# A change to a kernel

A Trainium2 kernel in raw Bass. Each change is traced through the code before it is run; then its result is given, and at the end why.

## The inputs

From the reference program:

~~~python
D_MODEL = 1024
BATCH = 1
SEQ = 128
DEPTH = 2
DEC_BATCH = 1
DEC_SEQ = 512
PAST_LEN = 128
GRID_W = 64
GLA_HEADS = 4
GLA_DK = 128
GLA_DV = 256
GLA_LOWRANK = 16
GLA_TAU = 16.0
GLA_CHUNK = 64
FNET_GROUPS = 4
FNET_DG = 128
PEER_HEADS = 8
PEER_NKEYS = 128
PEER_DQ = 256
PEER_TOPK = 16
PEER_EXPERTS = PEER_NKEYS * PEER_NKEYS
PEER_BLOCK = 128
ROPE_THETA = 10000.0
EPS = 1e-6
QK_W = GLA_HEADS * GLA_DK
V_W = GLA_HEADS * GLA_DV
F_W = FNET_GROUPS * FNET_DG
IN_W = 2 * QK_W + 2 * V_W + 2 * GLA_LOWRANK + F_W + 2 * D_MODEL
kernel_name = "hybrid_gla_fnet_peer_diffusion_step"
_drawn_inputs = setup_inputs
def setup_inputs(seed: int = 0) -> dict:
    key = jax.random.key(seed)
    ks = jax.random.split(key, 24)
    f32 = jnp.float32
    nrm = lambda k, shape, s: jax.random.normal(k, shape, f32) * s
    D = D_MODEL
    return {
        "x_prompt": nrm(ks[0], (BATCH, SEQ, D), 1.0),
        "x_sample": nrm(ks[1], (DEC_BATCH, DEC_SEQ, D), 1.0),
        "state_gla": nrm(ks[2], (DEC_BATCH, DEPTH, 2, GLA_HEADS, GLA_DK, GLA_DV), 2.0),
        "c": nrm(ks[3], (DEC_BATCH, D), 1.0),
        "c_ctx": nrm(ks[4], (D,), 1.0),
        "w_mod": nrm(ks[5], (DEPTH, D, 6 * D), 0.5 * D ** -0.5),
        "b_mod": nrm(ks[6], (DEPTH, 6 * D), 0.02),
        "norm1": 1.0 + nrm(ks[7], (DEPTH, D), 0.02),
        "w_in": nrm(ks[8], (DEPTH, D, IN_W), D ** -0.5),
        "w_af": nrm(ks[9], (DEPTH, GLA_LOWRANK, QK_W), GLA_LOWRANK ** -0.5),
        "b_af": nrm(ks[10], (DEPTH, QK_W), 0.1),
        "w_ab": nrm(ks[11], (DEPTH, GLA_LOWRANK, QK_W), GLA_LOWRANK ** -0.5),
        "b_ab": nrm(ks[12], (DEPTH, QK_W), 0.1),
        "gla_norm": 1.0 + nrm(ks[13], (DEPTH, V_W), 0.02),
        "w_gla_out": nrm(ks[14], (DEPTH, V_W, D), V_W ** -0.5),
        "w_four_out": nrm(ks[15], (DEPTH, F_W, D), F_W ** -0.5),
        "w_out": nrm(ks[16], (DEPTH, D, D), D ** -0.5),
        "norm2": 1.0 + nrm(ks[17], (DEPTH, D), 0.02),
        "w_query": nrm(ks[18], (DEPTH, D, PEER_HEADS * PEER_DQ), D ** -0.5),
        "sub_keys": nrm(ks[19], (DEPTH, PEER_HEADS, 2, PEER_NKEYS, PEER_DQ // 2), (PEER_DQ // 2) ** -0.5),
        "expert_u": nrm(ks[20], (DEPTH, PEER_EXPERTS, D), D ** -0.5),
        "expert_v": nrm(ks[21], (DEPTH, PEER_EXPERTS, D), 1.0),
        "final_norm": 1.0 + nrm(ks[22], (D,), 0.02),
    }
def setup_inputs(seed=0):
    import zlib
    import numpy as np
    out = dict(_drawn_inputs(seed))
    spreads = {}
    factors = {'state_gla': 2.973, 'gla_norm': 3.782, 'final_norm': 2.822}
    for name, (base, spread) in spreads.items():
        noise = np.random.default_rng([zlib.crc32(name.encode()), seed]).standard_normal(out[name].shape)
        drawn = base * np.exp(spread * noise) if base else spread * noise
        out[name] = __import__('jax').numpy.asarray(drawn.astype(out[name].dtype))
    for name, factor in factors.items():
        out[name] = (out[name] * factor).astype(out[name].dtype)
    return out
~~~

## The kernel

This version passes the check below. Parts that the changes do not touch are left out, as marked.

~~~python
from contextlib import ExitStack
import concourse.bass as bass
import numpy as np
from concourse import mybir
F32 = mybir.dt.float32
F32R = mybir.dt.float32r
U32 = mybir.dt.uint32
ALU = mybir.AluOpType
ACT = mybir.ActivationFunctionType
AX_X = mybir.AxisListType.X
P = 128
D = 1024
KC = D // P
DEPTH = 2
TP, TS = 128, 512
T = TP + TS
NT = T // P
GRID_W = 64
HEADS, DV = 4, 256
# ... lines 20 to 25 left out
PH = 8
NKEYS = 128
TOPK = 16
WIDE, NARROW = 4, 4
NWIDE = WIDE * TOPK
NCAND = NWIDE + (TOPK - WIDE) * NARROW
# ... lines 32 to 39 stand in the diff
Q0, K0, V0 = 0, QK_W, 2 * QK_W
R0 = V0 + V_W
# ... lines 42 to 44 left out
ZF0 = ZG0 + D
C_ID, C_IOTA, C_ROT, C_COS, C_SIN = 0, 128, 256, 384, 896
C_MF, C_MB, C_RESET, C_CDSD = 1408, 1536, 1664, 2304
C_W = 2560
START = 32
SLOTS = 6
WCOLS = 256
MOD_B = 6 * D // (SLOTS * WCOLS)
OUT_SLOTS = [4, 5, 0, 1]
# ... lines 54 to 61 stand in the diff
    rot = np.zeros((128, 128))
    for base in (0, 64):
# ... lines 64 to 91 left out
def build(nc, x_prompt, x_sample, state_gla, c, c_ctx, w_mod, b_mod, norm1, w_in, w_af, b_af, w_ab, b_ab,
# ... lines 93 to 97 left out
    def place(name, shape, dt=F32, at=None):
        n = int(np.prod(shape[1:])) * 4
        off = cursor[0] if at is None else at[0]
        t = nc.alloc_sbuf_tensor_at(name, shape, dt, offset=off)
        nxt = (off + n + 31) & ~31
        if at is None:
            cursor[0] = nxt
        else:
            at[0] = nxt
        return t
    cst_at = cursor[0]
    cst = place("cst", [P, C_W])
    xT = place("xT", [P, KC, T])
    hL = place("hL", [P, KC, T], F32R, at=[cursor[0]])
    hT = place("hT", [P, KC, T])
# ... lines 113 to 115 left out
    lbase = place("lbase", [P, 1])
# ... lines 117 to 121 left out
    modT = place("modT", [P, 48, 2])
# ... lines 123 to 150 left out
    ring0 = nc.sbuf_usable_end - SLOTS * KC * WCOLS * 4 & ~31
# ... lines 152 to 157 left out
    slot = [place(f"slot{i}", [P, KC, WCOLS], at=rg) for i in range(SLOTS - 1)] + [last_slot]
# ... lines 159 to 175 left out
        n, at = (KC if i < 3 else GROUPS), ring0 + (i + 1) * KC * WCOLS * 4
# ... lines 177 to 182 left out
    for i, number in enumerate(OUT_SLOTS):
        at = ring0 + (number + 1) % SLOTS * KC * WCOLS * 4
        oraw.append(place(f"oraw{i}", [P, KC, P], at=[at]))
        owL.append(place(f"owL{i}", [P, KC, P], F32R, at=[at]))
        owH.append(place(f"owH{i}", [P, KC, P], F32R, at=[at + KC * P * 4]))
    sg.append(place("sg0", [P, T], at=[ring0 + 4 * KC * WCOLS * 4 + 2 * GROUPS * P * 4]))
# ... lines 189 to 223 stand in the diff
    ident = cst[:, C_ID:C_ID + 128]
    rotT = cst[:, C_ROT:C_ROT + 128]
    iota = cst[:, C_IOTA:C_IOTA + 128]
    cos, sin = cst[:, C_COS:C_COS + TS], cst[:, C_SIN:C_SIN + TS]
    mask = [cst[:, C_MF:C_MF + 128].bitcast(U32), cst[:, C_MB:C_MB + 128].bitcast(U32)]
    reset = cst[:, C_RESET:C_RESET + T]
    cdsd = cst[:, C_CDSD:C_CDSD + 256]
    with ExitStack() as ctx:
        pair = [ctx.enter_context(nc.psum_tensor(f"pair{i}", [P, D], F32)) for i in range(4)]
        ps = [pair[i // 2][:, (i % 2) * 512:(i % 2 + 1) * 512] for i in range(8)]
        semaphores = []
        def sem(name):
            semaphores.append(ctx.enter_context(nc.semaphore(name)))
            return semaphores[-1]
        def pool_load(name):
            return ctx.enter_context(nc.semaphore(name))
# ... lines 240 to 246 stand in the diff
        s_set = sem("constants_set")
# ... lines 248 to 261 left out
        s_zm, s_ym, s_ze, s_mg, s_out, s_x1 = (sem("z_mm"), sem("y_mm"), sem("z_exp"), sem("merged"), sem("out_mm"),
# ... lines 263 to 267 left out
        s_ms, s_owh, s_owl = sem("merged_split"), sem("w_out_high"), sem("w_out_low")
# ... lines 269 to 276 stand in the diff
                                            sem("diagonals_ready"))
        s_pv, s_on2, s_ot, s_xu, s_x2 = (sem("v_rows_added"), sem("expert_out_copied"), sem("expert_out_turned"),
# ... lines 279 to 281 left out
        s_mr, s_mt, s_scf = sem("mod_row_copied"), sem("mod_turned"), sem("scores_used")
        s_passed = sem("waits_passed")
        def hold(eng, semaphore, value):
            eng.wait_ge(semaphore, value)
            eng.sem_inc(s_passed, 1)
        for n, semaphore in enumerate(semaphores):
# ... lines 288 to 290 left out
        ZC, OC = KC, KC
        def wcols_at(w, l, c0):
            return w[l][:, bass.ds(c0, WCOLS)].rearrange("(c p) n -> p c n", p=P)
# ... lines 294 to 296 left out
        def _(sp):
# ... lines 298 to 300 left out
            sp.dma_start(xnat[:, 1:NT, :], x_sample[0].rearrange("(t p) d -> p t d", p=P)).then_inc(s_x, 16)
# ... lines 302 to 308 stand in the diff
                        sp.dma_start(slot[s][:, :, :], wcols_at(w_mod, l, b * (SLOTS * WCOLS) + s * WCOLS)).then_inc(s_slot[s], 16)
                hold(sp, s_mod, l * (MOD_B * SLOTS) + MOD_B * SLOTS + START)
                with sp.Fori(0, HEADS) as h:
                    it = l * HEADS + h
                    hold(sp, s_qk, it + START)
                    sp.dma_start(slot[0][:, :, 0:P], w_in[l][:, bass.ds(h * P + Q0, P)].rearrange("(c p) n -> p c n", p=P)).then_inc(s_slot[0], 16)
                    sp.dma_start(slot[0][:, :, P:2 * P], w_in[l][:, bass.ds(h * P + K0, P)].rearrange("(c p) n -> p c n", p=P)).then_inc(s_slot[0], 16)
                    hold(sp, s_vm, it + START)
                    sp.dma_start(slot[1][:, :, :], wcols_at(w_in, l, h * DV + V0)).then_inc(s_slot[1], 16)
                    hold(sp, s_rm, it + START)
                    sp.dma_start(slot[2][:, :, :], wcols_at(w_in, l, h * DV + R0)).then_inc(s_slot[2], 16)
                    hold(sp, s_um, it + START)
                    sp.dma_start(slot[3][:, :, 0:P], w_in[l][:, bass.ds(h * P + U0, P)].rearrange("(c p) n -> p c n", p=P)).then_inc(s_slot[3], 16)
# ... lines 322 to 326 left out
                with sp.Fori(0, ZC) as z:
                    n = l * ZC + z
                    for i in range(4):
                        hold(sp, s_part[i], n + START)
                        w, c0 = ((w_in, ZG0), (w_in, ZF0), (w_gla_out, 0), (w_four_out, 0))[i]
                        sp.dma_start(wraw[i][:, :, :], w[l][:, bass.ds(z * P + c0, P)].rearrange("(c p) n -> p c n", p=P)).then_inc(s_slot[i], 16)
                hold(sp, s_f1, (l + 1) * (2 * NT) + START)
                for chunk in range(OC):
                    i = chunk % 4
                    if chunk >= 4:
                        hold(sp, s_out, l * OC + (chunk - 3) + START)
# ... lines 338 to 347 stand in the diff
            hold(sp, s_y, 32 + START)
        @block.gpsimd
        def _(pool):
# ... lines 351 to 353 left out
            with pool.Fori(0, DEPTH) as l:
# ... lines 355 to 364 left out
                with pool.Fori(0, HEADS) as h:
                    it = l * HEADS + h
                    hold(pool, s_gate, it + START)
                    pool.dma_start(wab[0:LOWRANK, 0, :], w_af[l][:, bass.ds(h * P, P)]).then_inc(s_wab, 16)
                    pool.dma_start(wab[LOWRANK:2 * LOWRANK, 1, :], w_ab[l][:, bass.ds(h * P, P)]).then_inc(s_wab, 16)
                    hold(pool, s_om, it * 3 + START)
# ... lines 371 to 418 stand in the diff
                return pe.matmul(out, lhsT, rhs, start=first, stop=last)
            def both(big, small, lhsT, rhs, first, last):
                mm(big, lhsT, rhs[:, TP:T], first, last)
                return mm(small, lhsT, rhs[:, 0:TP], first, last)
            HALF = T // 2
            halves = [slice(0, HALF), slice(HALF, T)]
# ... lines 425 to 439 left out
            pe.transpose(ps[7][:, 0:24], rows0[:, :], ident[0:24, 0:24]).then_inc(s_rowsT, 1)
# ... lines 441 to 452 left out
            with pe.Fori(0, DEPTH) as l:
# ... lines 454 to 497 left out
                def head(h, more):
# ... lines 499 to 530 left out
                    for d in range(2):
                        for t in range(NT):
                            dst = ps[5][:, d * P:(d + 1) * P] if t == 0 else ps[4 + 2 * d][:, (t - 1) * P:t * P]
                            tt = slice(t * P, (t + 1) * P)
# ... lines 535 to 547 left out
                    for t in range(NT):
                        bank, at = 4 + t // 2, (t % 2) * DV
# ... lines 550 to 599 left out
                with pe.Fori(0, ZC) as z:
                    n = l * ZC + z
                    for i in range(4):
# ... lines 603 to 605 left out
                        elif i == 2:
                            pe.wait_ge(s_mg, n + START)
# ... lines 608 to 615 left out
                for chunk in range(OC):
                    i = chunk % 4
                    pe.wait_ge(s_owl, l * OC + chunk + 1 + START)
                    if chunk >= 4:
                        pe.wait_ge(s_x1, l * OC + (chunk - 3) + START)
                    for k in range(KC):
                        if chunk == 0 and k == 0:
                            pe.wait_ge(s_ze, l * ZC + ZC + START)
# ... lines 624 to 626 left out
                        last = three(2 * i, owH[i][:, k, :], owL[i][:, k, :], mH[:, k, :], mL[:, k, :], k == 0, k == KC - 1)
# ... lines 628 to 692 stand in the diff
            for t in range(NT):
# ... lines 694 to 702 left out
        def _(act):
            def af(out, in_, fn, **kw):
                return nc.scalar.activation(out, in_, fn, **kw)
# ... lines 706 to 711 left out
            def squares(before, chunk_ready=None, after_chunk=None):
                for k in range(KC):
                    if chunk_ready is not None:
                        act.wait_ge(chunk_ready[0], chunk_ready[1] + k + 1 + START)
                    af(hT[:, k, :], xT[:, k, :], ACT.Square).then_inc(s_sq, 1)
# ... lines 717 to 725 left out
            with act.Fori(0, DEPTH) as l:
# ... lines 727 to 804 left out
                def gates(z, more):
# ... lines 806 to 809 left out
                    act.wait_ge(s_mg, n + START)
# ... lines 811 to 828 left out
                gates(ZC - 1, False)
                def high_out(chunk):
                    if chunk < OC:
                        i = chunk % 4
                        act.wait_ge(s_slot[OUT_SLOTS[i]], 16 * (fills_before(OUT_SLOTS[i], l) + OUT_FILLS[i] + chunk // 4 + 1) + START)
                        af(owH[i][:, :, :], oraw[i][:, :, :], ACT.Copy).then_inc(s_owh, 1)
# ... lines 835 to 871 stand in the diff
                        act.wait_ge(s_pv, l * (NT * PICKS) + (n - 1) * GS + START)
# ... lines 873 to 881 stand in the diff
        def _(dve):
            v = nc.vector
            tt, ts, stt = v.tensor_tensor, v.tensor_scalar, v.scalar_tensor_tensor
            def normalise(which):
                for k in which:
                    tt(hT[:, k, :], xT[:, k, :], rs[:, :], ALU.mult)
# ... lines 888 to 907 left out
            for i in range(2 * NT):
                dve.wait_ge(s_xt, i + 1 + START)
                t, j = i // 2, i % 2
                v.tensor_copy(xT[:, 4 * j:4 * j + 4, t * P:(t + 1) * P], ps[j][:, :].rearrange("p (a n) -> p a n", a=4)).then_inc(s_xc, 1)
# ... lines 912 to 920 left out
            with dve.Fori(0, DEPTH) as l:
# ... lines 922 to 1035 left out
                def merge(z, more):
# ... lines 1037 to 1056 left out
                    tt(mT[:, bass.ds(z, 1), :].rearrange("p a n -> p (a n)"), sg[0][:, :], sg[1][:, :], ALU.add).then_inc(s_mg, 1)
# ... lines 1058 to 1069 left out
                tt(mL[:, KC - 1, :], mT[:, KC - 1, :], mH[:, KC - 1, :].bitcast(F32), ALU.subtract).then_inc(s_ms, 1)
                for chunk in range(2, 4):
                    low_out(chunk)
                for chunk in range(OC):
                    dve.wait_ge(s_out, l * OC + chunk + 1 + START)
                    bank = 2 * (chunk % 4)
                    for a, lo, hi in ((0, 0, TP), (1, TP, T // 2), (1, T // 2, T)):
                        part = ps[bank][:, lo:hi] if hi <= T // 2 else ps[bank + 1][:, 0:T // 2]
                        last = stt(xT[:, chunk, lo:hi], part, modT[:, 16 + chunk, a:a + 1], xT[:, chunk, lo:hi], ALU.mult, ALU.add)
                    last.then_inc(s_x1, 1)
# ... lines 1080 to 1130 stand in the diff
                    dve.drain()
                    for s in range(2):
# ... lines 1133 to 1197 stand in the diff
            for i in range(2 * NT):
                dve.wait_ge(s_yt, i + 1 + START)
                t, j = i // 2, i % 2
                v.tensor_copy(ynat[:, t, j * 512:(j + 1) * 512], ps[4 + j][:, :]).then_inc(s_yc, 1)
def fills_before(s, l):
    return l * FILLS[s]
# ... lines 1204 to 1233 left out
~~~

## The check

Each version is built for the chip and then run in the instruction-level simulator with its race detector on. The run must end, and the outputs must be finite and agree with the reference within bounds. A version can fail by a data race, a semaphore race, a deadlock, NaN or inf, wrong values, a read of memory that it has not written, or a refusal by the build. The simulator fills memory that was never written with NaN and refuses most reads of bytes that still belong to an earlier tile.

## Change 1, to the kernel above

~~~diff
--- before.py
+++ after.py
@@ -32,8 +32,12 @@
 EXPERTS = NKEYS * NKEYS
 PICKS = PH * TOPK
 GS = 8
+HALF_G = PICKS // (2 * GS)
 NG = PICKS // GS
-U_RING, V_RING = 16, 16
+U_RING, V_RING = 8, 8
+HH = PH // 2
+UNITS = 2 * NT
+Q_GROUPS = {0: 0, 1: 1, 3: 2, 4: 3, 6: 4, 8: 5, 10: 6, 11: 7}
 EPS = 1e-6
 ROPE_THETA = 10000.0
 LOWEST = -3.0e38
@@ -54,8 +58,9 @@
 HEAD_FILLS = MOD_B
 MERGE_FILLS = [HEAD_FILLS + 2 * HEADS] + 3 * [HEAD_FILLS + HEADS]
 OUT_FILLS = [MOD_B, MOD_B, MERGE_FILLS[0] + KC, MERGE_FILLS[1] + KC]
-QUERY_FILLS = OUT_FILLS[2] + 2
-FILLS = [QUERY_FILLS + PH, OUT_FILLS[3] + 2, MERGE_FILLS[2] + KC, MERGE_FILLS[3] + KC, MOD_B + 2, MOD_B + 2]
+QUERY_SLOTS = [2, 3]
+QUERY_FILLS = [MERGE_FILLS[i] + KC for i in QUERY_SLOTS]
+FILLS = [OUT_FILLS[2] + 2, OUT_FILLS[3] + 2, QUERY_FILLS[0] + PH, QUERY_FILLS[1] + PH, MOD_B + 2, MOD_B + 2]
 def constants():
     c = np.zeros((P, C_W), np.float32)
     c[:, C_ID:C_ID + 128] = np.eye(128)
@@ -189,35 +194,38 @@
     sg.append(place("sg1", [P, T], at=[uT_at]))
     assert uT_at + T * 4 <= ring0
     p = [base]
-    wsel = place("wsel", [P, 3, NT, P], at=p)
+    wts = place("wts", [P, NT, P], at=p)
     idx = place("idx", [P, NT, P], U32, at=p)
-    pq = [p[0]]
-    qryT = place("qryT", [P, 2, T], at=pq)
-    skey = place("skey", [P, 2, P], at=pq)
-    skT = place("skT", [P, 2, P], at=pq)
-    sc = place("sc", [P, NT, 2, P], at=pq)
-    top = place("top", [P, NT, 2, TOPK], at=pq)
-    ti = place("ti", [P, NT, 2, TOPK], U32, at=pq)
-    tif = place("tif", [P, 2, NT, TOPK], at=pq)
-    cand = place("cand", [P, NT, NCAND], at=pq)
-    best = place("best", [P, NT, TOPK], at=pq)
-    sel = place("sel", [P, NT, TOPK], U32, at=pq)
-    parts_int = place("parts_int", [P, 4, NT, TOPK], U32, at=pq)
-    parts = place("parts", [P, 4, NT, TOPK], at=pq)
-    place_no = place("place_no", [P, NT, TOPK], at=pq)
-    step = place("step", [P, 2, NT, TOPK], at=pq)
-    rank_ab = place("rank_ab", [P, 2, NT, TOPK], at=pq)
-    hot = place("hot", [P, 2, NT, TOPK, TOPK], at=pq)
-    bsum = place("bsum", [P, NT], at=pq)
-    assert pq[0] <= ring0
+    sc = place("sc", [P, HH, 2, P], at=p)
+    hot = place("hot", [P, HH, TOPK, TOPK], at=p)
+    top = place("top", [P, HH, 2, TOPK], at=p)
+    ti = place("ti", [P, HH, 2, TOPK], U32, at=p)
+    tif = place("tif", [P, 2, HH, TOPK], at=p)
+    cand = place("cand", [P, HH, NCAND], at=p)
+    best = place("best", [P, HH, TOPK], at=p)
+    sel = place("sel", [P, HH, TOPK], U32, at=p)
+    parts_int = place("parts_int", [P, 4, HH, TOPK], U32, at=p)
+    parts = place("parts", [P, 4, HH, TOPK], at=p)
+    place_no = place("place_no", [P, HH, TOPK], at=p)
+    step = place("step", [P, 2, HH, TOPK], at=p)
+    rank_ab = place("rank_ab", [P, 2, HH, TOPK], at=p)
+    keyf = place("keyf", [P, 2, HH, TOPK], at=p)
+    bsum = place("bsum", [P, HH], at=p)
+    skey = [place(f"skey{i}", [P, 2, P], at=p) for i in range(2)]
+    skT = place("skT", [P, 2 * PH, P], at=p)
+    qp = [p[0]]
+    qryP = place("qryP", [P, 2 * PH, TP], at=qp)
+    qryL = place("qryL", [P, 2 * PH, TS], at=p)
     e = [p[0]]
     ubuf = [place(f"ubuf{i}", [P, D], at=e) for i in range(U_RING)]
     vbuf = [place(f"vbuf{i}", [P, D], at=e) for i in range(V_RING)]
-    diag = [place(f"diag{i}", [P, GS, P], at=e) for i in range(2)]
     araw = [place(f"araw{i}", [P, GS], at=e) for i in range(2)]
     gel = [place(f"gel{i}", [P, GS], at=e) for i in range(2)]
     coef = [place(f"coef{i}", [P, GS], at=e) for i in range(2)]
-    onat = place("onat", [P, D], at=e)
+    assert e[0] <= ring0 + 3 * KC * WCOLS * 4, (e[0], ring0)
+    onat = place("onat", [P, D], at=[ring0 + 3 * KC * WCOLS * 4])
+    e = [ring0 + 5 * KC * WCOLS * 4]
+    diag = [place(f"diag{i}", [P, GS, P], at=e) for i in range(2)]
     assert e[0] <= nc.sbuf_usable_end, (e[0], nc.sbuf_usable_end)
     xnat = place("xnat", [P, NT, D], at=[base])
     ynat = place("ynat", [P, NT, D], at=[base])
@@ -240,7 +248,7 @@
         s_const, s_x, s_rows = sem("const_loaded"), sem("x_loaded"), pool_load("rows_loaded")
         s_slot = [sem(f"slot{i}_loaded") for i in range(SLOTS)]
         s_wlr, s_wab, s_init, s_table = pool_load("wlr_loaded"), pool_load("wab_loaded"), pool_load("states_loaded"), sem("table_loaded")
-        s_skey = pool_load("subkeys_loaded")
+        s_skey = [pool_load(f"subkeys{i}_loaded") for i in range(2)]
         s_gu = [pool_load(f"u_rows{i}_gathered") for i in range(U_RING)]
         s_gv = [pool_load(f"v_rows{i}_gathered") for i in range(V_RING)]
         s_new, s_y = sem("new_state_stored"), sem("y_stored")
@@ -269,8 +277,7 @@
         s_hms, s_os, s_fs = sem("mixer_h_split"), sem("o_split"), sem("fourier_split")
         s_qm, s_qc, s_kt, s_ktc, s_sm, s_sc = (sem("query_mm"), sem("query_copied"), sem("keys_turned"),
                                               sem("keys_copied"), sem("score_mm"), sem("scores_copied"))
-        s_eq, s_key = sem("rank_onehots"), sem("keys_resolved")
-        s_d, s_e, s_sel = sem("best_minus_max"), sem("best_exp"), sem("slots_chosen")
+        s_d, s_e = sem("best_minus_max"), sem("best_exp")
         s_tab = sem("tables_loaded")
         s_idx = sem("experts_chosen")
         s_xn, s_dot, s_gel, s_coef, s_diag = (sem("x_natural"), sem("dots_done"), sem("gelu_done"), sem("coef_ready"),
@@ -302,7 +309,7 @@
             with sp.Fori(0, DEPTH) as l:
                 hold(sp, s_x2, l * KC + START)
                 hold(sp, s_out, l * OC + START)
-                hold(sp, s_qm, l * PH + START)
+                hold(sp, s_qm, l * (2 * PH) + START)
                 with sp.Fori(0, MOD_B) as b:
                     for s in range(SLOTS):
                         hold(sp, s_mod, l * (MOD_B * SLOTS) + b * SLOTS + START)
@@ -338,10 +345,12 @@
                     elif i >= 2:
                         hold(sp, s_part[i - 2], l * ZC + ZC + START)
                     sp.dma_start(oraw[i][:, :, :], w_out[l][:, chunk * P:(chunk + 1) * P].rearrange("(c p) n -> p c n", p=P)).then_inc(s_slot[OUT_SLOTS[i]], 16)
-                hold(sp, s_out, l * OC + (OC - 1) + START)
-                with sp.Fori(0, PH) as h:
-                    hold(sp, s_qm, l * PH + h + START)
-                    sp.dma_start(slot[0][:, :, :], wcols_at(w_query, l, h * WCOLS)).then_inc(s_slot[0], 16)
+                hold(sp, s_mg, l * ZC + ZC + START)
+                for i in range(2 * PH):
+                    if i >= 2:
+                        hold(sp, s_qm, l * (2 * PH) + i - 1 + START)
+                    s = QUERY_SLOTS[i % 2]
+                    sp.dma_start(slot[s][:, :, :], wcols_at(w_query, l, (i % PH) * WCOLS)).then_inc(s_slot[s], 16)
             hold(sp, s_yc, NT * 2 + START)
             sp.dma_start(y_prompt[0], ynat[:, 0, :]).then_inc(s_y, 16)
             sp.dma_start(y_sample[0].rearrange("(t p) d -> p t d", p=P), ynat[:, 1:NT, :]).then_inc(s_y, 16)
@@ -371,48 +380,28 @@
                     for d in range(2):
                         pool.dma_start(hist[:, d, 3, :], state_gla[0, l, d, h]).then_inc(s_init, 16)
                 hold(pool, s_x1, l * OC + OC + START)
-                def load_keys(h):
-                    hold(pool, s_kt, l * PH + h + START)
-                    pool.dma_start(skey[:, :, :], sub_keys[l, h].rearrange("s k d -> k s d")).then_inc(s_skey, 16)
-                def resolve(h, sides):
-                    hold(pool, s_eq, l * PH + h + 1 + START)
-                    flat = hot[:, 0:sides, :, :, :].rearrange("p s t k a -> p (s t) k a")
-                    keys = tif[:, 0:sides, :, :].rearrange("p s t a -> p (s t) a")
-                    nc.gpsimd.tensor_tensor(flat, flat, keys.unsqueeze(2).to_broadcast([P, sides * NT, TOPK, TOPK]), ALU.mult)
-                    n = TOPK // 2
-                    while n > 1:
-                        pool.drain()
-                        nc.gpsimd.tensor_tensor(flat[:, :, :, 0:n], flat[:, :, :, 0:n], flat[:, :, :, n:2 * n], ALU.add)
-                        n //= 2
-                    pool.drain()
-                    nc.gpsimd.tensor_tensor(wsel[:, 1:1 + sides, :, bass.ds(h * TOPK, TOPK)], hot[:, 0:sides, :, :, 0],
-                                            hot[:, 0:sides, :, :, 1],
-                                            ALU.add).then_inc(s_key, 1)
-                load_keys(0)
-                with pool.Fori(0, PH - 1) as h:
-                    load_keys(h + 1)
-                    resolve(h, 2)
-                resolve(PH - 1, 1)
-                hold(pool, s_idx, l + 1 + START)
-                def gather_u(n, j):
-                    at = n * GS + j
-                    if j == 0 and n >= U_RING // GS:
-                        hold(pool, s_dot, l * (NT * NG) + n - U_RING // GS + 1 + START)
+                for h in range(PH):
+                    if h >= 2:
+                        hold(pool, s_kt, l * PH + h - 1 + START)
+                    pool.dma_start(skey[h % 2][:, :, :], sub_keys[l, h].rearrange("s k d -> k s d")).then_inc(s_skey[h % 2], 16)
+                def gather_u(at):
+                    if at % (PICKS // 2) == 0:
+                        hold(pool, s_idx, l * UNITS + at // (PICKS // 2) + 1 + START)
+                    if at >= U_RING and at % 2 == 0:
+                        hold(pool, s_dot, l * (NT * PICKS) + at - U_RING + 2 + START)
                     pool.indirect_dma_start(ubuf[at % U_RING][:, :], None, u_rows, bass.IndirectOffsetOnAxis(
                         ap=idx[:, at // PICKS, at % PICKS:at % PICKS + 1], axis=0)).then_inc(s_gu[at % U_RING], 16)
-                def gather_v(n, j):
-                    at = n * GS + j
-                    if at >= V_RING:
-                        hold(pool, s_pv, l * (NT * PICKS) + at - V_RING + 1 + START)
+                def gather_v(at):
+                    if at >= V_RING and at % 2 == 0:
+                        hold(pool, s_pv, l * (NT * PICKS) + at - V_RING + 2 + START)
                     pool.indirect_dma_start(vbuf[at % V_RING][:, :], None, v_rows, bass.IndirectOffsetOnAxis(
                         ap=idx[:, at // PICKS, at % PICKS:at % PICKS + 1], axis=0)).then_inc(s_gv[at % V_RING], 16)
-                for j in range(GS):
-                    gather_u(0, j)
-                for n in range(NT * NG):
-                    for j in range(GS):
-                        if n + 1 < NT * NG:
-                            gather_u(n + 1, j)
-                        gather_v(n, j)
+                for at in range(GS):
+                    gather_u(at)
+                for at in range(NT * PICKS):
+                    if at + GS < NT * PICKS:
+                        gather_u(at + GS)
+                    gather_v(at)
         @block.tensor
         def _(pe):
             def mm(out, lhsT, rhs, first, last):
@@ -628,65 +617,97 @@
                     last.then_inc(s_out, 1)
                 pe.wait_ge(s_x1, l * OC + OC + START)
                 sum_squares(2 * l + 1)
-                def queries(h, it, first=False):
-                    pe.wait_ge(s_slot[0], 16 * (fills_before(0, l) + QUERY_FILLS) + 16 * h + 16 + START)
-                    pe.wait_ge(s_qc, it + START)
+                def query_weights(i):
+                    s = QUERY_SLOTS[i % 2]
+                    pe.wait_ge(s_slot[s], 16 * (fills_before(s, l) + QUERY_FILLS[i % 2] + i // 2 + 1) + START)
+                    return slot[s]
+                def context_queries(h):
+                    w = query_weights(h)
+                    if h >= 2:
+                        pe.wait_ge(s_qc, l * (2 * PH) + h - 1 + START)
+                        pe.wait_ge(s_ktc, l * PH + h - 1 + START)
+                    at = (h % 2) * 2 * P
                     for j in range(2):
                         for k in range(KC):
-                            if first and j == 0:
+                            if h == 0 and j == 0:
                                 pe.wait_ge(s_h, l * (2 * KC) + KC + k + 1 + START)
-                            last = both(ps[2 * j][:, :], ps[2 * j + 1][:, 0:TP], slot[0][:, k, j * P:(j + 1) * P],
-                                        hT[:, k, :], k == 0, k == KC - 1)
+                            last = mm(ps[6 + j][:, at:at + P], w[:, k, j * P:(j + 1) * P], hT[:, k, 0:TP], k == 0, k == KC - 1)
                     last.then_inc(s_qm, 1)
-                    pe.wait_ge(s_skey, 16 * it + 16)
-                    pe.wait_ge(s_ktc, it + START)
+                    pe.wait_ge(s_skey[h % 2], 16 * (l * (PH // 2) + h // 2 + 1))
                     for j in range(2):
-                        last = pe.transpose(ps[7][:, j * P:(j + 1) * P], skey[:, j, :], ident)
+                        last = pe.transpose(ps[6 + j][:, at + P:at + 2 * P], skey[h % 2][:, j, :], ident)
                     last.then_inc(s_kt, 1)
-                def scores(it):
-                    pe.wait_ge(s_ktc, it + 1 + START)
-                    pe.wait_ge(s_qc, it + 1 + START)
-                    pe.wait_ge(s_sc, it + START)
-                    for t in range(NT):
-                        for j in range(2):
-                            at = (t % 2) * 256 + j * P
-                            last = mm(ps[4 + t // 2][:, at:at + P], qryT[:, j, t * P:(t + 1) * P], skT[:, j, :], True, True)
+                def latent_queries(h):
+                    w = query_weights(PH + h)
+                    pe.wait_ge(s_qc, l * (2 * PH) + PH + h + START)
+                    if h == 0:
+                        pe.wait_ge(s_ktc, l * PH + PH + START)
+                    for j in range(2):
+                        for k in range(KC):
+                            last = mm(ps[6 + j][:, :], w[:, k, j * P:(j + 1) * P], hT[:, k, TP:T], k == 0, k == KC - 1)
+                    last.then_inc(s_qm, 1)
+                def score(h, t):
+                    for j in range(2):
+                        q = qryP[:, 2 * h + j, :] if t == 0 else qryL[:, 2 * h + j, (t - 1) * P:t * P]
+                        at = (h % HH) * 2 * P + j * P
+                        last = mm(pair[2][:, at:at + P], q, skT[:, 2 * h + j, :], True, True)
+                    return last
+                def context_scores(h):
+                    pe.wait_ge(s_qc, l * (2 * PH) + h + 1 + START)
+                    pe.wait_ge(s_ktc, l * PH + h + 1 + START)
+                    if h == HH:
+                        pe.wait_ge(s_sc, l * UNITS + 1 + START)
+                    last = score(h, 0)
+                    if h % HH == HH - 1:
+                        last.then_inc(s_sm, 1)
+                def latent_scores(u):
+                    pe.wait_ge(s_sc, l * UNITS + u + START)
+                    pe.wait_ge(s_qc, l * (2 * PH) + PH + (u % 2 + 1) * HH + START)
+                    for h in range((u % 2) * HH, (u % 2 + 1) * HH):
+                        last = score(h, u // 2)
                     last.then_inc(s_sm, 1)
-                queries(0, l * PH, first=True)
-                with pe.Fori(0, PH - 1) as h:
-                    scores(l * PH + h)
-                    queries(h + 1, l * PH + h + 1)
-                scores(l * PH + PH - 1)
-                pe.wait_ge(s_sc, l * PH + PH + START)
                 def turn_x(t):
-                    if t >= 2:
-                        pe.wait_ge(s_dot, l * (NT * NG) + (t - 1) * NG + START)
+                    if t >= 1:
+                        pe.wait_ge(s_dot, l * (NT * PICKS) + t * PICKS + START)
                     for k in range(KC):
-                        last = pe.transpose(pair[t % 2][:, k * P:(k + 1) * P], hT[:, k, t * P:(t + 1) * P], ident)
+                        last = pe.transpose(pair[0][:, k * P:(k + 1) * P], hT[:, k, t * P:(t + 1) * P], ident)
                     last.then_inc(s_xn, 1)
                 def turn_out(t):
                     pe.wait_ge(s_on2, l * NT + t + 1 + START)
+                    if t == 0:
+                        pe.wait_ge(s_qc, l * (2 * PH) + 2 * PH + START)
+                    else:
+                        pe.wait_ge(s_xu, l * (NT - 1) + t + START)
                     for k in range(KC):
-                        last = pe.transpose(pair[2 + t % 2][:, k * P:(k + 1) * P], onat[:, k * P:(k + 1) * P], ident)
+                        last = pe.transpose(pair[3][:, k * P:(k + 1) * P], onat[:, k * P:(k + 1) * P], ident)
                     last.then_inc(s_ot, 1)
-                turn_x(0)
-                turn_x(1)
+                for h in range(PH):
+                    context_queries(h)
+                    if h == 0:
+                        turn_x(0)
+                    else:
+                        context_scores(h - 1)
+                context_scores(PH - 1)
                 for n in range(NT * NG):
                     t, g = n // NG, n % NG
-                    if g == 0 and t >= 2:
-                        pe.wait_ge(s_xu, l * (NT - 1) + t - 1 + START)
+                    if g == 0 and t >= 1:
+                        pe.wait_ge(s_on2, l * NT + t + START)
                     pe.wait_ge(s_diag, l * (NT * NG) + n + 1 + START)
                     for j in range(GS):
                         at = n * GS + j
                         pe.wait_ge(s_gv[at % V_RING], gathered(V_RING, l, at))
                         for q in range(2):
-                            last = mm(pair[2 + t % 2][:, q * 512:(q + 1) * 512], diag[n % 2][:, j, :],
+                            last = mm(pair[1][:, q * 512:(q + 1) * 512], diag[n % 2][:, j, :],
                                       vbuf[at % V_RING][:, q * 512:(q + 1) * 512], at % PICKS == 0, at % PICKS == PICKS - 1)
                         last.then_inc(s_pv, 1)
-                    if g == 3 and t >= 1:
+                    if n in Q_GROUPS:
+                        latent_queries(Q_GROUPS[n])
+                    if n % HALF_G == 5 and n // HALF_G + 2 < UNITS:
+                        latent_scores(n // HALF_G + 2)
+                    if g == NG - 2 and t < NT - 1:
+                        turn_x(t + 1)
+                    if g == 1 and t >= 1:
                         turn_out(t - 1)
-                    if g == 9 and 1 <= t < NT - 1:
-                        turn_x(t + 1)
                 turn_out(NT - 1)
                 sum_squares(2 * l + 2)
             pe.wait_ge(s_h, (2 * DEPTH + 1) * KC + START)
@@ -835,37 +856,37 @@
                 for chunk in range(4):
                     high_out(chunk)
                 squares(2 * l + 1, (s_x1, l * OC), lambda k: high_out(k + 4))
-                def query_copies(it):
-                    act.wait_ge(s_qm, it + 1 + START)
-                    act.wait_ge(s_sm, it + START)
-                    for j in range(2):
-                        af(qryT[:, j, TP:T], ps[2 * j][:, :], ACT.Copy)
-                        last = af(qryT[:, j, 0:TP], ps[2 * j + 1][:, 0:TP], ACT.Copy)
-                    last.then_inc(s_qc, 1)
-                    act.wait_ge(s_kt, it + 1 + START)
-                    af(skT[:, :, :], ps[7][:, 0:2 * P], ACT.Copy).then_inc(s_ktc, 1)
-                def select_head(it, more):
-                    act.wait_ge(s_sm, it + 1 + START)
-                    act.wait_ge(s_scf, it + START)
-                    af(sc[:, 0:2, :, :], ps[4][:, :], ACT.Copy)
-                    af(sc[:, 2:4, :, :], ps[5][:, :], ACT.Copy)
-                    af(sc[:, 4, :, :], ps[6][:, 0:2 * P], ACT.Copy).then_inc(s_sc, 1)
-                    if more:
-                        query_copies(it + 1)
-                    act.wait_ge(s_d, it + 1 + START)
+                halves3 = pair[3][:, :].rearrange("p (b n) -> p b n", b=2)
+                def context_query_copies(h):
+                    at = (h % 2) * 2 * P
+                    act.wait_ge(s_qm, l * (2 * PH) + h + 1 + START)
+                    af(qryP[:, 2 * h:2 * h + 2, :], halves3[:, :, at:at + P], ACT.Copy).then_inc(s_qc, 1)
+                    act.wait_ge(s_kt, l * PH + h + 1 + START)
+                    af(skT[:, 2 * h:2 * h + 2, :], halves3[:, :, at + P:at + 2 * P], ACT.Copy).then_inc(s_ktc, 1)
+                def latent_query_copies(h):
+                    act.wait_ge(s_qm, l * (2 * PH) + PH + h + 1 + START)
+                    af(qryL[:, 2 * h:2 * h + 2, :], halves3, ACT.Copy).then_inc(s_qc, 1)
+                def score_copies(u):
+                    act.wait_ge(s_sm, l * UNITS + u + 1 + START)
+                    act.wait_ge(s_scf, l * UNITS + u + START)
+                    af(sc[:, :, :, :].rearrange("p h s k -> p (h s k)"), pair[2][:, :], ACT.Copy).then_inc(s_sc, 1)
+                def exps(u):
+                    act.wait_ge(s_d, l * UNITS + u + 1 + START)
                     af(best[:, :, :], best[:, :, :], ACT.Exp).then_inc(s_e, 1)
-                query_copies(l * PH)
-                with act.Fori(0, PH - 1) as h:
-                    select_head(l * PH + h, True)
-                select_head(l * PH + PH - 1, False)
                 def copy_out(t):
                     act.wait_ge(s_pv, l * (NT * PICKS) + (t + 1) * PICKS + START)
                     if t >= 1:
                         act.wait_ge(s_ot, l * NT + t + START)
-                    af(onat[:, :], pair[2 + t % 2][:, :], ACT.Copy).then_inc(s_on2, 1)
+                    af(onat[:, :], pair[1][:, :], ACT.Copy).then_inc(s_on2, 1)
+                for h in range(PH):
+                    context_query_copies(h)
+                    if h == HH:
+                        score_copies(0)
+                score_copies(1)
+                exps(0)
                 for n in range(NT * NG):
                     t, g = n // NG, n % NG
-                    act.wait_ge(s_dot, l * (NT * NG) + n + 1 + START)
+                    act.wait_ge(s_dot, l * (NT * PICKS) + (n + 1) * GS + START)
                     af(gel[n % 2][:, :], araw[n % 2][:, :], ACT.Gelu_apprx_tanh).then_inc(s_gel, 1)
                     act.wait_ge(s_coef, l * (NT * NG) + n + 1 + START)
                     if n >= 2:
@@ -873,9 +894,14 @@
                     for j in range(GS):
                         last = af(diag[n % 2][:, j, :], ident, ACT.Copy, scale=coef[n % 2][:, j:j + 1])
                     last.then_inc(s_diag, 1)
-                    if g == 2 and t >= 1:
-                        copy_out(t - 1)
-                copy_out(NT - 1)
+                    if n - 1 in Q_GROUPS:
+                        latent_query_copies(Q_GROUPS[n - 1])
+                    if n % HALF_G == 6 and n // HALF_G + 2 < UNITS:
+                        score_copies(n // HALF_G + 2)
+                    if n % HALF_G == 5 and n // HALF_G + 1 < UNITS:
+                        exps(n // HALF_G + 1)
+                    if g == NG - 1:
+                        copy_out(t)
                 squares(2 * l + 2, (s_x2, l * KC))
             act.wait_ge(s_new, DEPTH * HEADS * 2 * 16 + START)
         @block.vector
@@ -1080,51 +1106,60 @@
                     if 1 <= chunk <= 4:
                         low_out(chunk + 3)
                 norm(2 * l + 1, lambda k, q: nscale[:, 1, k, q:q + 1], lambda k, q: modT[:, 24 + k, q:q + 1])
-                def choose(h, more):
-                    it = l * PH + h
-                    hold(dve, s_sc, it + 1 + START)
-                    lists = [(t, s) for t in range(NT) for s in range(2)]
+                def choose(u):
+                    t, first = u // 2, (u % 2) * HH * TOPK
+                    own = slice(first, first + HH * TOPK)
+                    hold(dve, s_sc, l * UNITS + u + 1 + START)
+                    lists = [(h, s) for h in range(HH) for s in range(2)]
                     for rank in range(2):
                         r8 = slice(8 * rank, 8 * rank + 8)
-                        for t, s in lists:
-                            v.max(top[:, t, s, r8], sc[:, t, s, :])
                         dve.drain()
-                        for t, s in lists:
-                            last = v.max_index(ti[:, t, s, r8], top[:, t, s, r8], sc[:, t, s, :])
-                        if rank == 1:
-                            last.then_inc(s_scf, 1)
+                        for i, (h, s) in enumerate(lists):
+                            v.max(top[:, h, s, r8], sc[:, h, s, :])
+                            if i % 4 == 3:
+                                yield
+                        dve.drain()
+                        for i, (h, s) in enumerate(lists):
+                            last = v.max_index(ti[:, h, s, r8], top[:, h, s, r8], sc[:, h, s, :])
+                            if rank == 1 and i == 2 * HH - 1:
+                                last.then_inc(s_scf, 1)
+                            if i % 4 == 3:
+                                yield
                         dve.drain()
                         if rank == 0:
-                            for t, s in lists:
-                                v.match_replace(sc[:, t, s, :], top[:, t, s, r8], sc[:, t, s, :], LOWEST)
-                            dve.drain()
+                            for i, (h, s) in enumerate(lists):
+                                v.match_replace(sc[:, h, s, :], top[:, h, s, r8], sc[:, h, s, :], LOWEST)
+                                if i % 4 == 3:
+                                    yield
                     for c0, a0, na, nb in ((0, 0, WIDE, TOPK), (NWIDE, WIDE, TOPK - WIDE, NARROW)):
                         tt(cand[:, :, c0:c0 + na * nb].rearrange("p t (a b) -> p t a b", b=nb),
-                           top[:, :, 0, a0:a0 + na].unsqueeze(3).to_broadcast([P, NT, na, nb]),
-                           top[:, :, 1, 0:nb].unsqueeze(2).to_broadcast([P, NT, na, nb]), ALU.add)
-                    dve.drain()
+                           top[:, :, 0, a0:a0 + na].unsqueeze(3).to_broadcast([P, HH, na, nb]),
+                           top[:, :, 1, 0:nb].unsqueeze(2).to_broadcast([P, HH, na, nb]), ALU.add)
+                    yield
                     for rank in range(2):
                         r8 = slice(8 * rank, 8 * rank + 8)
-                        for t in range(NT):
-                            v.max(best[:, t, r8], cand[:, t, :])
                         dve.drain()
-                        for t in range(NT):
-                            v.max_index(sel[:, t, r8], best[:, t, r8], cand[:, t, :])
+                        for h in range(HH):
+                            v.max(best[:, h, r8], cand[:, h, :])
+                        dve.drain()
+                        for h in range(HH):
+                            v.max_index(sel[:, h, r8], best[:, h, r8], cand[:, h, :])
+                        yield
                         dve.drain()
                         if rank == 0:
-                            for t in range(NT):
-                                v.match_replace(cand[:, t, :], best[:, t, r8], cand[:, t, :], LOWEST)
-                            dve.drain()
+                            for h in range(HH):
+                                v.match_replace(cand[:, h, :], best[:, h, r8], cand[:, h, :], LOWEST)
+                            yield
                     v.tensor_copy(bsum[:, :], best[:, :, 0])
                     for i, (bits, op) in enumerate(((4, ALU.logical_shift_right), (TOPK - 1, ALU.bitwise_and),
                                                     (2, ALU.logical_shift_right), (NARROW - 1, ALU.bitwise_and))):
                         ts(parts_int[:, i, :, :], sel[:, :, :], bits, None, op)
                     v.tensor_copy(place_no[:, :, :], sel[:, :, :])
-                    dve.drain()
-                    tt(best[:, :, :], best[:, :, :], bsum[:, :].unsqueeze(2).to_broadcast([P, NT, TOPK]), ALU.subtract).then_inc(s_d, 1)
+                    v.tensor_copy(tif[:, :, :, :], ti[:, :, :, :].rearrange("p h s k -> p s h k"))
+                    dve.drain()
+                    tt(best[:, :, :], best[:, :, :], bsum[:, :].unsqueeze(2).to_broadcast([P, HH, TOPK]), ALU.subtract).then_inc(s_d, 1)
                     v.tensor_copy(parts[:, :, :, :], parts_int[:, :, :, :])
-                    dve.wait_ge(s_key, it + START)
-                    v.tensor_copy(tif[:, :, :, :], ti[:, :, :, :].rearrange("p t s k -> p s t k"))
+                    yield
                     dve.drain()
                     stt(step[:, 0, :, :], parts[:, 2, :, :], float(NWIDE // NARROW - WIDE), parts[:, 0, :, :], ALU.subtract, ALU.subtract)
                     tt(step[:, 1, :, :], parts[:, 3, :, :], parts[:, 1, :, :], ALU.subtract)
@@ -1133,65 +1168,68 @@
                         stt(step[:, s, :, :], place_no[:, :, :], float(NWIDE), step[:, s, :, :], ALU.is_ge, ALU.mult)
                     dve.drain()
                     tt(rank_ab[:, :, :, :], parts[:, 0:2, :, :], step[:, :, :, :], ALU.add)
-                    dve.drain()
                     for s in range(2):
-                        last = tt(hot[:, s, :, :, :].rearrange("p t k a -> p (t k) a"),
-                                  rank_ab[:, s, :, :].rearrange("p t k -> p (t k)").unsqueeze(2).to_broadcast([P, NT * TOPK, TOPK]),
-                                  iota[:, 0:TOPK].unsqueeze(1).to_broadcast([P, NT * TOPK, TOPK]), ALU.is_equal)
-                        if s == 1 if more else s == 0:
-                            last.then_inc(s_eq, 1)
-                    if not more:
+                        yield
                         dve.drain()
-                        tt(hot[:, 1, :, :, :], hot[:, 1, :, :, :],
-                           tif[:, 1, :, :].unsqueeze(2).to_broadcast([P, NT, TOPK, TOPK]), ALU.mult)
+                        tt(hot[:, :, :, :].rearrange("p h k a -> p (h k) a"),
+                           rank_ab[:, s, :, :].rearrange("p h k -> p (h k)").unsqueeze(2).to_broadcast([P, HH * TOPK, TOPK]),
+                           iota[:, 0:TOPK].unsqueeze(1).to_broadcast([P, HH * TOPK, TOPK]), ALU.is_equal)
                         dve.drain()
-                        v.tensor_reduce(wsel[:, 2, :, bass.ds(h * TOPK, TOPK)], hot[:, 1, :, :, :], AX_X, ALU.add)
-                    dve.wait_ge(s_e, it + 1 + START)
+                        tt(hot[:, :, :, :], hot[:, :, :, :], tif[:, s, :, :].unsqueeze(2).to_broadcast([P, HH, TOPK, TOPK]), ALU.mult)
+                        yield
+                        dve.drain()
+                        v.tensor_reduce(keyf[:, s, :, :], hot[:, :, :, :], AX_X, ALU.add)
+                    dve.drain()
+                    stt(keyf[:, 0, :, :], keyf[:, 0, :, :], float(NKEYS), keyf[:, 1, :, :], ALU.mult, ALU.add)
+                    dve.drain()
+                    ts(idx[:, t, own], keyf[:, 0, :, :].rearrange("p h k -> p (h k)"), lbase[:, :], None, ALU.add).then_inc(s_idx, 1)
+                    yield
+                    dve.wait_ge(s_e, l * UNITS + u + 1 + START)
                     v.tensor_reduce(bsum[:, :], best[:, :, :], AX_X, ALU.add)
                     dve.drain()
                     v.reciprocal(bsum[:, :], bsum[:, :])
                     dve.drain()
-                    tt(wsel[:, 0, :, bass.ds(h * TOPK, TOPK)], best[:, :, :],
-                       bsum[:, :].unsqueeze(2).to_broadcast([P, NT, TOPK]), ALU.mult).then_inc(s_sel, 1)
-                with dve.Fori(0, PH - 1) as h:
-                    choose(h, True)
-                choose(PH - 1, False)
-                dve.drain()
-                dve.wait_ge(s_key, l * PH + PH + START)
-                stt(wsel[:, 1, :, :], wsel[:, 1, :, :], float(NKEYS), wsel[:, 2, :, :], ALU.mult, ALU.add)
-                dve.drain()
-                ts(idx[:, :, :], wsel[:, 1, :, :], lbase[:, :], None, ALU.add).then_inc(s_idx, 1)
-                dve.drain()
-                ts(lbase[:, :], lbase[:, :], float(EXPERTS), None, ALU.add)
+                    tt(wts[:, t, own].rearrange("p (h k) -> p h k", k=TOPK), best[:, :, :],
+                       bsum[:, :].unsqueeze(2).to_broadcast([P, HH, TOPK]), ALU.mult)
+                    dve.drain()
                 def coefficients(n):
                     t, g = n // NG, n % NG
                     dve.wait_ge(s_gel, l * (NT * NG) + n + 1 + START)
-                    tt(coef[n % 2][:, :], gel[n % 2][:, :], wsel[:, 0, t, g * GS:(g + 1) * GS], ALU.mult).then_inc(s_coef, 1)
+                    tt(coef[n % 2][:, :], gel[n % 2][:, :], wts[:, t, g * GS:(g + 1) * GS], ALU.mult).then_inc(s_coef, 1)
                 def update(t):
                     dve.wait_ge(s_ot, l * NT + t + 1 + START)
                     at = slice(t * P, (t + 1) * P)
                     q = 0 if t == 0 else 1
                     for k in range(KC):
-                        last = stt(xT[:, k, at], pair[2 + t % 2][:, k * P:(k + 1) * P], modT[:, 40 + k, q:q + 1], xT[:, k, at],
+                        last = stt(xT[:, k, at], pair[3][:, k * P:(k + 1) * P], modT[:, 40 + k, q:q + 1], xT[:, k, at],
                                    ALU.mult, ALU.add)
                         if t == NT - 1:
                             last.then_inc(s_x2, 1)
                     if t < NT - 1:
                         last.then_inc(s_xu, 1)
+                for _ in choose(0):
+                    pass
                 for n in range(NT * NG):
                     t, g = n // NG, n % NG
+                    if n % HALF_G == 0:
+                        picking = choose(n // HALF_G + 1) if n // HALF_G + 1 < UNITS else iter(())
                     if g == 0:
                         dve.wait_ge(s_xn, l * NT + t + 1 + START)
                     for j in range(GS):
                         at = n * GS + j
                         dve.wait_ge(s_gu[at % U_RING], gathered(U_RING, l, at))
-                        last = v.tensor_tensor_reduce(ubuf[at % U_RING][:, :], pair[t % 2][:, :], ubuf[at % U_RING][:, :],
-                                                      1.0, 0.0, ALU.mult, ALU.add, araw[n % 2][:, j:j + 1])
+                        v.tensor_tensor_reduce(ubuf[at % U_RING][:, :], pair[0][:, :], ubuf[at % U_RING][:, :],
+                                               1.0, 0.0, ALU.mult, ALU.add, araw[n % 2][:, j:j + 1]).then_inc(s_dot, 1)
                         if j == 1 and n >= 1:
                             coefficients(n - 1)
-                    last.then_inc(s_dot, 1)
-                    if g == 8 and t >= 1:
+                        if j % 2 == 1:
+                            next(picking, None)
+                    if n % HALF_G == HALF_G - 1:
+                        for _ in picking:
+                            pass
+                    if g == 4 and t >= 1:
                         update(t - 1)
+                ts(lbase[:, :], lbase[:, :], float(EXPERTS), None, ALU.add)
                 coefficients(NT * NG - 1)
                 update(NT - 1)
             norm(2 * DEPTH, lambda k, q: cols0[:, 16 + k:17 + k], lambda k, q: None)
~~~

### Trace

1. Hunks in order.
- Constants: HALF_G = 128/16 = 8, U_RING = V_RING = 8, HH = 4, UNITS = 10, and the Q_GROUPS table.
- Fills: the w_query loads move from slot 0 to slots 2 and 3.
- Layout: new wts, idx, sc, hot and the rest per half of the heads, skey pair, skT, and qryP over qryL. The rings follow, with onat and diag at fixed ring offsets.
- Semaphores: s_skey becomes two; s_eq, s_key and s_sel go.
- SP: 16 w_query loads, paced by s_qm.
- Pool: key loads, no resolve, single-pick gathers paced by s_dot, s_pv and s_idx.
- PE: context queries and scores, then latent queries and scores inside the expert loop; pair[0] holds x, pair[1] sums, pair[2] scores, pair[3] queries and turned output.
- ACT: copies, exps, gelu, diagonals, copy_out.
- DVE: choose(u) becomes a generator advanced inside the dot loop.

2. Fills. Slots 2 and 3 each take 8 query loads per layer (i = 0, 2, .., 14 and 1, 3, .., 15). QUERY_FILLS is MERGE_FILLS + KC, and FILLS adds PH = 8. PE waits for `i // 2 + 1` fills. For i = 15 that is 8, which matches. SP load i waits for s_qm >= i - 1, so load 2 waits for query 0 to finish reading slot 2. The counts close.

3. Memory reuse. Does qryL damage qryP? They start at the same address: qp copies p[0] before qryL moves p. ACT writes qryL only after a latent s_qm. PE issued all the context scores before that matmul, and the Trainium skill's TensorE page says matmuls complete in program order, so the qryP reads are over. Does onat share bytes with slot 2 (ring0 + 3 slots)? It appears to, since slot i sits at ring0 + (i + 1) slots. Slot 2 is last read by latent query 6 at n = 10, and onat is first written after 128 s_pv steps, which PE reaches at n = 15. That reuse is ordered. The space total rests on base, whose lines are left out, so it cannot be formed.

4. Gathers. gather_u(8) waits for s_dot >= 2, which frees slots 0 and 1. gather_u(at) with at even waits for at - 6 dots, which covers picks at - 8 and at - 7. V does the same with s_pv. Can the two block each other? gather_v(8) follows gather_u(16), which needs 10 dots, so picks 8 and 9 must be gathered. Those were issued at at = 0 and 1. s_pv >= 2 then needs diag(0), which needs coefficients(0) at DVE n = 1, j = 1, just after dot 9. That chain moves.

5. Context phase. context_scores(3) gives s_sm = 1 after context_queries(4). ACT copies queries 0..4 and then runs score_copies(0). context_scores(4) waits for s_sc >= 1. Unit 1 closes s_sm = 2. ACT then waits for s_scf >= 1, which choose(0) gives on its eighth rank-1 max_index. exps(0) follows with s_d = 1, and choose(0), which DVE drains whole before the loop, gets s_e = 1. No cycle here.

6. PSUM banks in this phase. context_queries(h) ends its matmuls in banks 6 and 7 with s_qm, then PE writes key transposes into the same banks at columns `at + P:at + 2 * P`, while ACT may read columns `at:at + P`. Query 1 also writes columns 256.. of both banks without waiting for copy 0. The columns are disjoint, so no bytes race, and no accumulation group stays open. The Trainium skill's PSUM page nonetheless calls two engines in one bank and quadrant at once a collision, and no printed wait separates them. This is a fault whose showing depends on overlap in time. It stays open.

7. DVE's generator inside the dot loop. At n = 0 `picking = choose(1)`. It is advanced at `if j % 2 == 1: next(picking, None)`, so four times per group (j = 1, 3, 5, 7). The yields of one choose:
- rank 0 of the lists: max 2, max_index 2, match_replace 2, giving 6;
- rank 1: 2 + 2, giving 10;
- after cand: 11;
- best, rank 0: 12 and 13; rank 1: 14;
- after s_d and the parts copy: 15;
- hot, s = 0: 16 and 17; s = 1: 18 and 19;
- after s_idx: 20.

The 21st next therefore runs `dve.wait_ge(s_e, l * UNITS + u + 1 + START)`, with u = 1: s_e >= 2 + START.

8. Where does the 21st next fall? Groups 0..4 use 20 nexts. The 21st comes at n = 5, j = 1, after dot 41 (42 dots done) and coefficients(4). DVE then stands on s_e = 2 before it issues dot 42.

9. Who raises s_e to 2? Only exps(1). On ACT, `if n % HALF_G == 5 and n // HALF_G + 1 < UNITS: exps(n // HALF_G + 1)` puts it at the end of iteration n = 5. That iteration begins with `act.wait_ge(s_dot, ... + (n + 1) * GS + START)`, 48 dots, and then waits for s_coef >= 6. coefficients(5) is issued only by DVE at n = 6, j = 1. DVE has given 42 dots and 5 coefs. Each engine's stream is in order, so ACT cannot reach exps(1), and DVE cannot leave its wait.

10. Could another increment free it? exps(0) gives only 1. s_d for unit 1 was raised at the 15th next, in group 3, so ACT could have run exps(1) after iteration 3 or 4, but it is not placed there. The loop is unrolled Python and no count depends on data. Pool and PE raise neither s_e nor s_dot in this loop. The cycle is closed in layer 0.

11. Remaining places. latent_scores(2) at n = 5 needs s_qc for latent heads 0..3, whose last copy is in ACT's n = 5. That itself sits behind the 48 dots and is held by the same stop. latent_scores(3) at n = 13 and score_copies(3) at n = 14 agree. turn_x(t + 1) after g = 14 waits for (t + 1) * 128 dots, and DVE needs from PE only what precedes it. copy_out(t) at g = 15 and update at g = 4 are consistent.

12. Weighing. The DVE/ACT cycle at group 5 holds on every schedule. The shared banks 6 and 7 occur earlier but need overlap in time, and a detector that counts bank sharing across disjoint columns. The forecast is a hang: DVE waiting on s_e at n = 5, j = 1, and ACT waiting on s_dot for 48. A bank-conflict report is the second possibility.

Verdict before the run: it deadlocks (chance of passing: 4 in 100).

### Result

The version failed with a data race.

~~~text
PsumBankConflict: PSUM bank conflict (core 0): Activation READ(pair3) and the earlier PE WRITE(pair3) both use PSUM bank 6, partitions 0-31, and nothing orders them: the earlier instruction is PE instruction #2965 and engine Activation is only synchronized with PE instructions through #2950.
Prior Instruction I-8348 :  PE Matmult out=[dt.float32@pair3_set+256:[[1024, 128], [1, 128]]] in=[dt.float32@hT_52_set+2560:[[5120, 128], [1, 128]], dt.float32@slot3_96_set+1024:[[2048, 128], [1, 128]]] start_tensor_calc=False stop_tensor_calc=False tile_size=(128, 128) tile_position=(0, 0) 
Current Instruction I-11940 : ACT Activation wait:S[query_mm]>=R[Activation_tmp_11937] out=[dt.float32@qryP_155_set:[[2048, 128], [1, 256]]] in=[dt.float32@pair3_set:[[1024, 128], [512, 2], [1, 128]], 0, 1, 0] func=ActivationFunctionType.Copy  update:S[query_copied]++1
~~~

## Trying a fix

Step 6 found it: PE #2965 writes bank 6 at `pair3_set+256`, while ACT's `query_copied` copy reads column 0, synchronized only through #2950. Adjacent heads need separate banks and copies after `s_kt`. Steps 7 to 10's `exps` cycle is mended too; a wait on `s_x2` guards the final `pair[3]` reads.

~~~diff
--- before.py
+++ after.py
@@ -627,14 +627,14 @@
                         pe.wait_ge(s_qc, l * (2 * PH) + h - 1 + START)
                         pe.wait_ge(s_ktc, l * PH + h - 1 + START)
-                    at = (h % 2) * 2 * P
+                    bank = 6 - 4 * (h % 2)
                     for j in range(2):
                         for k in range(KC):
                             if h == 0 and j == 0:
                                 pe.wait_ge(s_h, l * (2 * KC) + KC + k + 1 + START)
-                            last = mm(ps[6 + j][:, at:at + P], w[:, k, j * P:(j + 1) * P], hT[:, k, 0:TP], k == 0, k == KC - 1)
+                            last = mm(ps[bank + j][:, 0:P], w[:, k, j * P:(j + 1) * P], hT[:, k, 0:TP], k == 0, k == KC - 1)
                     last.then_inc(s_qm, 1)
                     pe.wait_ge(s_skey[h % 2], 16 * (l * (PH // 2) + h // 2 + 1))
                     for j in range(2):
-                        last = pe.transpose(ps[6 + j][:, at + P:at + 2 * P], skey[h % 2][:, j, :], ident)
+                        last = pe.transpose(ps[bank + j][:, P:2 * P], skey[h % 2][:, j, :], ident)
                     last.then_inc(s_kt, 1)
                 def latent_queries(h):
@@ -710,4 +710,5 @@
                         turn_out(t - 1)
                 turn_out(NT - 1)
+                pe.wait_ge(s_x2, l * KC + KC + START)
                 sum_squares(2 * l + 2)
             pe.wait_ge(s_h, (2 * DEPTH + 1) * KC + START)
@@ -859,9 +860,8 @@
                 halves3 = pair[3][:, :].rearrange("p (b n) -> p b n", b=2)
                 def context_query_copies(h):
-                    at = (h % 2) * 2 * P
-                    act.wait_ge(s_qm, l * (2 * PH) + h + 1 + START)
-                    af(qryP[:, 2 * h:2 * h + 2, :], halves3[:, :, at:at + P], ACT.Copy).then_inc(s_qc, 1)
+                    banks = pair[3 - 2 * (h % 2)][:, :].rearrange("p (b n) -> p b n", b=2)
                     act.wait_ge(s_kt, l * PH + h + 1 + START)
-                    af(skT[:, 2 * h:2 * h + 2, :], halves3[:, :, at + P:at + 2 * P], ACT.Copy).then_inc(s_ktc, 1)
+                    af(qryP[:, 2 * h:2 * h + 2, :], banks[:, :, 0:P], ACT.Copy).then_inc(s_qc, 1)
+                    af(skT[:, 2 * h:2 * h + 2, :], banks[:, :, P:2 * P], ACT.Copy).then_inc(s_ktc, 1)
                 def latent_query_copies(h):
                     act.wait_ge(s_qm, l * (2 * PH) + PH + h + 1 + START)
@@ -899,5 +899,5 @@
                     if n % HALF_G == 6 and n // HALF_G + 2 < UNITS:
                         score_copies(n // HALF_G + 2)
-                    if n % HALF_G == 5 and n // HALF_G + 1 < UNITS:
+                    if n % HALF_G == 4 and n // HALF_G + 1 < UNITS:
                         exps(n // HALF_G + 1)
                     if g == NG - 1:
~~~

Even heads use banks 6 and 7, odd heads banks 2 and 3; `s_kt` precedes both copies, and head h waits for both copies of h - 2. `pair[1]` is free until `s_diag`. `exps(1)` moves behind `coefficients(4)`, which DVE issues before its 21st `next`. The `s_x2` wait closes no cycle, since `update` needs only `s_ot`. Left-out bank users or memory reuse may still hide a fault, but a pass is likelier. Chance of passing: 66 in 100.

The patched version passed the check.

The run confirms that the bank edits, the `s_x2` wait and the `exps` move pass together; the patched version was not run on a chip, and no hunk ran alone. The patch cures the conflict but adds more order than the check was shown to need. The `s_x2` wait guesses at the banks of the left-out `sum_squares` and gives up its overlap with the last `update`. The query copies' wait for `s_kt` is part of the cure, since the key transposes of the same head write the same banks. Separate banks for adjacent heads were not strictly needed, as the try says: a wait for both copies of head h - 1 would also have ordered the accesses.

## Why change 1 failed

The deciding rule comes from the message and the Trainium skill's PSUM page: two engines in one bank and quadrant need an order, even at disjoint columns.

Before the change queries used `ps[0]` to `ps[3]` behind a wait for `s_qc`, and key transposes used `ps[7]` behind `s_ktc`. The new guard `if h >= 2:` exempts head 1 from both waits. For later heads the waits cover only the copies of head h - 2, so the copies of head h - 1, in the same banks, are unordered too.

The page says overlapping accesses raise `PSUM_COLLISION` and spoil reads, so a chip would likely be harmed when they overlap.

The trace in hindsight. Step 6 found the very pair, "Query 1 also writes columns 256.. of both banks without waiting for copy 0", but left it open. Step 12 then ranked it second because it would "need overlap in time". That was assumed, and so was step 6's "showing depends on overlap in time". The message objects to missing order, and head 1, exempt under `if h >= 2:`, has no order after head 0's copies on any schedule. The head 0 key transposes after `s_qm` already lacked it too. All this precedes the expert loop, so it is met first.

The hang of steps 7 to 10 survives a recount. It was not run, since the conflict stopped the simulator, and the patched version removes it in the same patch. There `if n % HALF_G == 4` puts `exps(1)` at the end of ACT's iteration 4. Its `s_d` comes at the 15th `next`, in group 3. ACT needs 40 dots and `coefficients(4)`, which DVE issues at n = 5, j = 1, just before the 21st `next` waits for `s_e`.

To carry over. When a change lets two engines access one PSUM bank in the same quadrant, whatever the columns and whether they read or write, look for an order covering every bank each access spans, the first iterations exempted by a guard included. An unordered pair counts as certain for the checker and is ranked by program position, ahead of a later hang.
